# A change to a kernel

A Trainium2 kernel in Tile. Each change is traced through the code before it is run; then its result is given, and at the end why.

## The inputs

From the reference program:

~~~python
D_MODEL = 2048
BATCH = 1
SEQ = 256
DEPTH = 4
N_MIXERS = 4
N_SSD = (DEPTH + 3) // 4
N_FOX = (DEPTH + 2) // 4
N_MLA = (DEPTH + 1) // 4
N_S5 = DEPTH // 4
ALPHA = (2.0 * DEPTH) ** 0.25
BETA = (8.0 * DEPTH) ** -0.25
LN_EPS = 1e-5
RMS_EPS = 1e-6
Q_BLOCK = 128
SSD_EXPAND = 2
SSD_D_INNER = SSD_EXPAND * D_MODEL
SSD_HEADDIM = 64
SSD_HEADS = SSD_D_INNER // SSD_HEADDIM
SSD_GROUPS = 8
SSD_STATE = 128
SSD_CONV = 4
SSD_CHUNK = 128
SSD_CONV_DIM = SSD_D_INNER + 2 * SSD_GROUPS * SSD_STATE
SSD_IN_DIM = SSD_D_INNER + SSD_CONV_DIM + SSD_HEADS
DT_PROJ_SCALE = 0.1
FOX_HEADS = 16
FOX_HEAD_DIM = D_MODEL // FOX_HEADS
FOX_WIDTH = FOX_HEADS * FOX_HEAD_DIM
FOX_IN_DIM = 4 * FOX_WIDTH + FOX_HEADS
FGATE_PROJ_SCALE = 0.1
MLA_HEADS = 16
MLA_Q_RANK = 512
MLA_KV_RANK = 512
MLA_NOPE = 128
MLA_ROPE = 64
MLA_V = 128
MLA_WIDTH = MLA_HEADS * MLA_V
MLA_IN_DIM = MLA_Q_RANK + MLA_KV_RANK + MLA_ROPE + MLA_WIDTH
ROPE_BASE = 10000.0
S5_WIDTH = D_MODEL
S5_GROUP = 16
~~~

The reference program's inputs, by name, type and shape:

~~~text
x: float32 [1, 256, 2048]
positions: int32 [1, 256]
ln_g: float32 [4, 2048]
ln_b: float32 [4, 2048]
ssd_w_in: float32 [1, 2048, 10304]
ssd_conv_w: float32 [1, 4, 6144]
ssd_conv_b: float32 [1, 6144]
ssd_dt_bias: float32 [1, 64]
ssd_a_log: float32 [1, 64]
ssd_d: float32 [1, 64]
ssd_norm_w: float32 [1, 4096]
ssd_w_out: float32 [1, 4096, 2048]
fox_w_in: float32 [1, 2048, 8208]
fox_f_bias: float32 [1, 16]
fox_w_out: float32 [1, 2048, 2048]
mla_w_in: float32 [1, 2048, 3136]
mla_q_norm: float32 [1, 512]
mla_kv_norm: float32 [1, 512]
mla_w_q_up: float32 [1, 512, 3072]
mla_w_kv_up: float32 [1, 512, 4096]
mla_w_out: float32 [1, 2048, 2048]
s5_w_in: float32 [1, 2048, 4096]
s5_lambda_re: float32 [1, 128, 64]
s5_lambda_im: float32 [1, 128, 64]
s5_log_step: float32 [1, 128]
s5_b_re: float32 [1, 128, 64, 16]
s5_b_im: float32 [1, 128, 64, 16]
s5_c_re: float32 [1, 128, 16, 64]
s5_c_im: float32 [1, 128, 16, 64]
s5_d: float32 [1, 2048]
s5_w_glu: float32 [1, 2048, 2048]
s5_b_glu: float32 [1, 2048]
s5_w_out: float32 [1, 2048, 2048]
~~~

## The kernel

This version passes the check below. Parts that the changes do not touch are left out, as marked.

~~~python
import heapq
import math
from contextlib import ExitStack
import numpy as np
import concourse.bass as bass
import concourse.tile as tile
from concourse import mybir
from concourse.masks import make_identity
F32 = mybir.dt.float32
F32R = mybir.dt.float32r
I32 = mybir.dt.int32
AF = mybir.ActivationFunctionType
ALU = mybir.AluOpType
AX = mybir.AxisListType
PSUM = bass.MemoryType.PSUM
P = 128
T = 256
D = 2048
KB = D // P
ALPHA = 8.0 ** 0.25
LN_EPS = 1e-5
RMS_EPS = 1e-6
BIG = 3.0e38
RSQRT_SEED = float(0x5F3759DF)
class Core:
    def __init__(self, tc, ctx, A):
        self.tc, self.nc, self.A = tc, tc.nc, A
        nc = self.nc
        pool = lambda name, bufs=1, **kw: ctx.enter_context(tc.tile_pool(name=name, bufs=bufs, **kw))
# ... lines 30 to 33 left out
        self.ps = pool("ps", 4, space=PSUM)
        self.dp = pool("dram", 1, space=bass.MemoryType.DRAM)
        self.ident = self.cp.tile([P, P], F32, name="ident")
# ... lines 37 to 41 left out
    def defer(self, n, fn, prio=0):
        self.seq += 1
        heapq.heappush(self.queue, (self.now + n, prio, self.seq, fn))
    def tick(self):
        self.now += 1
        while self.queue and self.queue[0][0] <= self.now:
            self.behind(heapq.heappop(self.queue)[3])
    def behind(self, fn):
        if self.last is None:
            return fn()
        with self.tc.issue_after(self.last):
            return fn()
    def hook(self):
        if self.hooks:
            self.hooks.pop(0)()
    def load_small(self):
        self.s5_in = self.cp.tile([P, 3, 64], F32, name="s5_in")
        for i, n in enumerate(("s5_lre", "s5_lim", "s5_ls")):
            self.nc.sync.dma_start(self.s5_in[:, i], self.A[n])
    def load_res(self, src):
        self.hres = self.cp.tile([P, 2, D], F32, tag="hres", name="hres")
        self.nc.sync.dma_start(self.hres, src.rearrange("(t p) d -> p t d", p=P))
    def store_res(self):
        self.res_d = self.dp.tile([T, D], F32, name="res_d")
        self.nc.sync.dma_start(self.res_d.rearrange("(t p) d -> p t d", p=P), self.hres)
    def causal(self, pool):
        m = pool.tile([P, 2, P], F32, name="mask")
        self.nc.gpsimd.memset(m, 0.0)
        self.nc.gpsimd.affine_select(m, m, [[0, 2], [-1, P]], ALU.is_ge, BIG, base=0, channel_multiplier=1)
        return m
    def raw(self, shape, name):
        return self.wp.tile(shape, F32, tag="raw", bufs=7, name=name)
    def half(self, src, i, n=2048, spare=None):
# ... lines 75 to 78 left out
        r = self.raw([P, n // 2], "raw")
        cols = [slice(p * (n // 2 // parts), (p + 1) * (n // 2 // parts)) for p in range(parts)]
        for p, c in enumerate(cols):
            if p:
                self.loads.pop(0)()
            nc.sync.dma_start(r[:, c], src[:, i * (n // 2) + c.start:i * (n // 2) + c.stop])
        if spare:
            if len(spare) == 1:
                (pool, t, b), = spare
                both = pool.tile([P, 2, n // 2], F32R, tag=t, bufs=b, name=f"w_{t}")
                hi, lo = both[:, 0], both[:, 1]
            else:
                hi, lo = (pool.tile([P, n // 2], F32R, tag=t, bufs=b, name=f"w_{t}") for pool, t, b in spare)
        else:
            hi, lo = (self.wp.tile([P, n // 2], F32R, tag=t, bufs=4, name=t) for t in ("whi", "wlo"))
        for c in cols:
            nc.scalar.copy(hi[:, c], r[:, c])
            nc.vector.tensor_tensor(lo[:, c], r[:, c], hi[:, c], op=ALU.subtract)
        return hi, lo
    def mm3(self, ps, s, m, first, last):
        mm = self.nc.tensor.matmul
        mm(ps, s[0], m[0], start=first, stop=False)
        mm(ps, s[0], m[1], start=False, stop=False)
        self.last = mm(ps, s[1], m[0], start=False, stop=last).ins
    def acc(self, name="acc"):
        return self.ps.tile([P, 512], F32, tag="acc", bufs=4, name=name)
    def aux(self, name="aux"):
        return self.ps.tile([P, 512], F32, tag="aux", bufs=4, name=name)
    def proj_T_steps(self, src, hT, ps, m=P, order=range(KB)):
        mm = self.nc.tensor.matmul
        for i in range(2):
            w = self.half(src, i, KB * m)
            for j in range(8):
                kb = 8 * i + j
                hi, lo = (x[:, j * m:(j + 1) * m] for x in w)
                mm(ps, hi, hT[2][order[kb]], start=kb == 0, stop=False)
                self.last = mm(ps[:, 0], lo, hT[0][order[kb]], start=False, stop=kb == KB - 1).ins
                if j == 7:
                    self.tick()
                yield
    def proj_T3(self, src, hT, ps):
        for i in range(2):
            w = self.half(src, i)
            for j in range(8):
                kb = 8 * i + j
                self.mm3(ps, [x[:, j * P:(j + 1) * P] for x in w], [x[kb] for x in hT[0:2]], kb == 0, kb == KB - 1)
            self.tick()
    def proj_T(self, src, hT, out, m=P, order=range(KB)):
        ps = self.acc("pT")[0:m].rearrange("p (n t) -> p n t", n=2)
        for _ in self.proj_T_steps(src, hT, ps, m, order):
            pass
        self.nc.vector.tensor_reduce(out, ps.rearrange("p n t -> p t n"), AX.X, ALU.add)
    def proj_tok(self, srcs, aT, n=512, before=None, tail=None, spare=None):
        ps = [self.acc("pt0"), self.acc("pt1")]
        N = 2 * len(srcs)
        h = 0
        hooked = bool(self.hooks)
        while h < N:
            last = tail is not None and h == N - 8
            m = 8 if last else 1
            if hooked and h == 0:
                m = 4 + len(spare or ())
                self.hooks = self.hooks(m)
            if before is not None:
                before(h - N + 8)
            ws = [self.half(srcs[(h + i) // 2], (h + i) % 2, 4 * n, spare[i - 4] if m > 1 and i > 3 else None) for i in range(m)]
            runs = [(i, t) for t in range(2) for i in range(m)] if m > 1 else [(0, None)]
            for r, (i, t) in enumerate(runs):
                if hooked:
                    self.hook()
                if last and r in tail:
                    tail[r](ps)
                for j in range(2):
                    for tt in range(2) if t is None else (t,):
# ... lines 153 to 155 left out
                        self.mm3(ps[tt][:, :n], a, w, kb == 0, kb == 2 * N - 1)
                if m == 1 or r % 2:
                    self.tick()
            h += m
        assert not hooked or not self.hooks
        return ps
    def proj_Tk(self, srcs, aT):
        ps = [self.acc("pk0"), self.acc("pk1")]
        mm = self.nc.tensor.matmul
        n = len(srcs)
        for q, src in enumerate(srcs):
            for i in range(2):
                w = self.half(src, i)
                for j in range(2):
                    kb = 4 * q + 2 * i + j
                    a = [x[kb] for x in aT[0:2]]
                    for c in range(4):
                        o = ps[c // 2][:, (c % 2) * T:(c % 2 + 1) * T]
                        ws = [x[:, j * 512 + c * P:j * 512 + (c + 1) * P] for x in w]
                        end = kb == 4 * n - 1 and c % 2 == 1
                        mm(o, ws[0], a[0], start=kb == 0 and c % 2 == 0, stop=False)
                        mm(o, ws[0], a[1], start=False, stop=False)
                        self.last = mm(o, ws[1], a[0], start=False, stop=end).ins
                self.tick()
        return [ps[c // 2][:, (c % 2) * T:(c % 2 + 1) * T] for c in range(4)]
    def rsqrt(self, v, n, tag):
        nc = self.nc
        seed = self.tp.tile([P, n], I32, tag=tag + "s", name="seed")
        nc.vector.tensor_scalar(seed, v.bitcast(I32), -0.5, RSQRT_SEED, op0=ALU.mult, op1=ALU.add)
        cur = seed.bitcast(F32)
        for it in range(3):
            t = self.tp.tile([P, n], F32, tag=tag + "t", name="nt")
            y = self.tp.tile([P, n], F32, tag=tag + "y", name="ny", bufs=4)
# ... lines 189 to 193 left out
    def rsqrt_half(self, h, tag):
        nc = self.nc
        seed = self.tp.tile([P, 1], I32, tag=tag + "s", name="seed")
        nc.vector.tensor_scalar(seed, h.bitcast(I32), -0.5, RSQRT_SEED - 2.0 ** 22 - 2.0 ** 31, op0=ALU.mult, op1=ALU.add)
        cur = seed.bitcast(F32)
        for it in range(3):
            t = self.tp.tile([P, 1], F32, tag=tag + "t", name="nt")
            y = self.tp.tile([P, 1], F32, tag=tag + "y", name="ny", bufs=4)
            nc.vector.tensor_scalar(t, cur, cur, h, op0=ALU.mult, op1=ALU.mult)
            nc.vector.tensor_scalar(y, t, 1.5, cur, op0=ALU.subtract, op1=ALU.mult)
            cur = y
        return cur
    def softplus_neg_abs(self, x, n, rows, work):
        nc = self.nc
        a, e, z, s = (work[0:rows, i * n:(i + 1) * n] for i in range(4))
        z2 = a
        nc.scalar.activation(a, x, AF.Abs)
# ... lines 211 to 221 left out
    def new_hT(self):
        tiles = [self.hp.tile([P, 2, 4, T], F32R, tag=f"h{c}", name=f"h{c}") for c in range(4)]
        return tuple([tiles[k // 4][:, i, k % 4] for k in range(KB)] for i in (0, 1, slice(0, 2)))
    def new_yT(self, pool, n=KB):
        yh = [pool.tile([P, T], F32R, name=f"yh{k}") for k in range(n)]
        yl = [pool.tile([P, T], F32R, name=f"yl{k}") for k in range(n)]
        return yh, yl
    def first_hT(self):
        nc, A = self.nc, self.A
        hT = self.new_hT()
        def load(k, n=2):
            raw = self.raw([P, n, T], "xraw")
            nc.sync.dma_start(raw, A["xT"][:, k:k + n, :])
            for j in range(n):
                nc.scalar.copy(hT[0][k + j], raw[:, j])
                nc.vector.tensor_tensor(hT[1][k + j], raw[:, j], hT[0][k + j], op=ALU.subtract)
        self.loads = [lambda k=k: load(k, 1) for k in range(2)] + [lambda k=k: load(k) for k in range(2, KB, 2)]
        return hT
    def split(self, hi, lo, f):
        self.nc.scalar.copy(hi, f)
        self.nc.vector.tensor_tensor(lo, f, hi, op=ALU.subtract)
    def out_layer(self, li, parts, gb_tiles, spare, out=None):
        nc = self.nc
        V = nc.vector
        st = self.tp.tile([P, 2, 4, 6], F32, tag="bnst", name="bnst")
        gb, mean, nm, rs = [None] * 8, [None] * 2, [None] * 2, [None] * 2
        hT = tuple([None] * KB for _ in range(3))
        def resid(t, cb, ps):
            r = self.hres[:, t, cb * 512:(cb + 1) * 512]
            V.scalar_tensor_tensor(r, r, ALPHA, ps, op0=ALU.mult, op1=ALU.add)
            V.bn_stats(st[:, t, cb, :], r)
        def stats(t):
            mv = self.tp.tile([P, 2], F32, tag="mv", name="mv", bufs=2)
            V.bn_aggr(mv, st[:, t])
            mean[t] = self.tp.tile([P, 1], F32, tag="mean", name="mean")
            V.tensor_scalar(mean[t], mv[:, 0:1], -1.0, None, op0=ALU.mult)
            ve = self.tp.tile([P, 1], F32, tag="ve", name="ve")
            V.tensor_scalar(ve, mv[:, 1:2], LN_EPS, 0.5, op0=ALU.add, op1=ALU.mult)
            rs[t] = self.rsqrt_half(ve, "ln")
            nm[t] = self.tp.tile([P, 1], F32, tag="nm", name="nm")
            V.scalar_tensor_tensor(nm[t], mv[:, 0:1], -1.0, rs[t], op0=ALU.mult, op1=ALU.mult)
# ... lines 263 to 282 left out
        def turn(t, k0, nk):
            c = k0 // 4
            if t == 0 and k0 % 4 == 0:
                x = self.hp.tile([P, 2, 4, T], F32R, tag=f"h{c}", name=f"h{c}")
                for i, n in enumerate((0, 1, slice(0, 2))):
                    hT[i][4 * c:4 * c + 4] = [x[:, n, k] for k in range(4)]
                tiles.append(x)
            pt = self.aux("ptr")
            for j in range(nk):
                nc.tensor.transpose(pt[:, j * P:(j + 1) * P], self.hres[:, t, (k0 + j) * P:(k0 + j + 1) * P], self.ident)
            src = pt[:, 0:nk * P].rearrange("p (a b) -> p a b", a=nk)
            hi, lo = (tiles[c][:, i, k0 % 4:k0 % 4 + nk, t * P:(t + 1) * P] for i in range(2))
            nc.scalar.copy(hi, src)
            V.tensor_tensor(lo, src, hi, op=ALU.subtract)
        tiles = []
        def load_gb(k):
            if k < 0:
                return
            c, i = divmod(k, 2)
            if gb[k] is None:
                pool, tag, n, bufs = gb_tiles.pop(0)
                x = pool.tile([P, n, 512], F32, tag=tag, name=f"gb{k}", bufs=bufs)
                gb[k:k + n] = [x[:, e] for e in range(n)]
            nc.sync.dma_start(gb[k], self.A[("ln_g", "ln_b")[i]][li:li + 1, c * 512:(c + 1) * 512].to_broadcast([P, 512]))
        def first(ps):
            resid(0, 3, ps[0])
            stats(0)
            aside = (0, 0, 2, 2) if out is not None else (3,) * 4
            for c in range(4):
                norm(0, 4 * c, 4, aside[c])
        for cb in range(3):
            for t, ps in enumerate(parts(cb, before=load_gb if cb == 2 else None)):
                resid(t, cb, ps)
        tail = {8: first}
        if out is None:
            tail[13] = lambda ps: turn(0, 0, 4)
            tail[15] = lambda ps: turn(0, 4, 4)
        ps = parts(3, tail=tail, spare=spare)
# ... lines 321 to 330 left out
        def hooks(m):
            at = {2: ((0, 8, 4),), m // 2 + 1: ((0, 12, 4),), m: ((1, 0, 2), (1, 2, 2)), m + 1: ((1, 4, 4),), m + 3: ((1, 8, 4),), m + 5: ((1, 12, 4),)}
            return [lambda k=k: [turn(*a) for a in at.get(k, ())] for k in range(m + 6)]
        self.hooks = hooks
        return hT
    def attend(self, logits, V, h, finish, shift=None):
        nc = self.nc
        def soft():
            lg = logits()
            mx = self.lt.tile([P, 2], F32, tag="mx", name="mx")
            nc.vector.tensor_reduce(mx[:, 0:1], lg[:, 0:128], AX.X, ALU.max)
            nc.vector.tensor_reduce(mx[:, 1:2], lg[:, 128:384], AX.X, ALU.max)
            nb = self.lt.tile([P, 2], F32, tag="nb", name="nb")
# ... lines 344 to 348 left out
            sm = self.lt.tile([P, 2], F32, tag="sm", name="sm")
            pr = self.lt.tile([P, 384], F32, tag="pr", name="pr")
            nc.scalar.activation(pr[:, 0:128], lg[:, 0:128], AF.Exp, bias=nb[:, 0:1], accum_out=sm[:, 0:1])
            nc.scalar.activation(pr[:, 128:384], lg[:, 128:384], AF.Exp, bias=nb[:, 1:2], accum_out=sm[:, 1:2])
            rc = self.lt.tile([P, 2], F32, tag="rc", name="rc")
# ... lines 354 to 357 left out
        def turn(pr):
            pT = self.aux("pT")
            for d, s in ((0, 0), (1, 2), (2, 1)):
                nc.tensor.transpose(pT[:, d * P:(d + 1) * P], pr[:, s * P:(s + 1) * P], self.ident)
            pt = self.lt.tile([P, 384], F32, tag="pt", name="pt")
            nc.scalar.copy(pt, pT[:, 0:384])
            self.defer(1, lambda: values(pt), -2)
        def values(pt):
            o = self.aux("o")
            v = V()
            nc.tensor.matmul(o[:, 0:256], v[:, 0, h * P:(h + 1) * P], pt[:, 0:256], start=True, stop=False)
            nc.tensor.matmul(o[:, 128:256], v[:, 1, h * P:(h + 1) * P], pt[:, 256:384], start=False, stop=True)
            finish(o)
        return soft
def ssd(C, hT, out):
    nc, A = C.nc, C.A
    mm, tr = nc.tensor.matmul, nc.tensor.transpose
    G, E, NH = 8, 8, 64
    with C.tc.tile_pool(name="ssd", bufs=1) as sp, C.tc.tile_pool(name="ssd_c", bufs=1) as vp, C.tc.tile_pool(name="ssd_t", bufs=1) as tp:
        arena = C.cp.tile([P, 4096], F32, tag="hres", name="arena")
        small = {}
        for k, shape in (("cw", [P, 48, 4]), ("cb", [P, 48]), ("nw", [P, 32]), ("dtb", [NH, 1]), ("alog", [NH, 1])):
            small[k] = sp.tile(shape, F32, name=k)
        cw, cb, nw, dtb = (small[k] for k in ("cw", "cb", "nw", "dtb"))
        dsk = sp.tile([P, NH], F32, name="dsk")
        a = sp.tile([NH, 1], F32, name="a")
        upm = sp.tile([P, P], F32, name="upm")
        def setup():
            for k in small:
                nc.sync.dma_start(small[k], A["ssd_" + k])
            nc.sync.dma_start(dsk, A["ssd_d"].to_broadcast([P, NH]))
            nc.vector.tensor_scalar(cw, cw, 0.5, None, op0=ALU.mult)
            nc.vector.tensor_scalar(cb, cb, 0.5, None, op0=ALU.mult)
            nc.scalar.activation(a, small["alog"], AF.Exp)
            nc.vector.tensor_scalar(a, a, -1.0, None, op0=ALU.mult)
            nc.gpsimd.memset(upm, BIG)
            nc.gpsimd.affine_select(upm, upm, [[1, P]], ALU.is_ge, -BIG, base=0, channel_multiplier=-1)
        C.defer(4, setup)
        yT = C.new_yT(sp, 32)
        acsT = sp.tile([NH, T], F32, name="acsT")
        acs_d = C.dp.tile([NH, T], F32, name="acs_d")
        tok = sp.tile([P, 6, NH], F32, name="tok")
        dt_t, acs_t, dte, eacs = [tok[:, c] for c in range(2)], [tok[:, 2 + c] for c in range(2)], tok[:, 4], tok[:, 5]
        def bc(x, g):
            return x[:, g * E:(g + 1) * E, None].to_broadcast([P, E, 64])
        def heads(x):
            return x.rearrange("p (e f) -> p e f", e=E)
        def conv(src, ti, pool_tag, bufs):
            u = vp.tile([P, T], F32, tag="u", name="u", bufs=2)
            C.proj_T(src, hT, u)
            c = vp.tile([P, T], F32, tag="conv", name="conv", bufs=2)
            nc.scalar.activation(c, u, AF.Identity, bias=cb[:, ti:ti + 1], scale=cw[:, ti, 3:4])
            for k in range(1, 4):
                nc.vector.scalar_tensor_tensor(c[:, k:], u[:, 0:T - k], cw[:, ti, 3 - k:4 - k], c[:, k:], op0=ALU.mult, op1=ALU.add)
            r = vp.tile([P, T], F32, tag=pool_tag, name=pool_tag, bufs=bufs)
            nc.scalar.activation(r, c, AF.Tanh)
            nc.vector.scalar_tensor_tensor(r, r, 1.0, c, op0=ALU.add, op1=ALU.mult)
            return r
        def decays():
# ... lines 417 to 425 left out
            for c in range(2):
                cs = slice(c * P, (c + 1) * P)
                nc.vector.tensor_tensor_scan(acsT[:, cs], one, x[:, cs], 0.0, op0=ALU.mult, op1=ALU.add)
            nc.scalar.dma_start(acs_d, acsT)
            nc.scalar.activation(x[:, 0:P], acsT[:, 0:P], AF.Exp, bias=acsT[:, P - 1:P], scale=-1.0)
            C.defer(2, lambda: turn_decays(dtT, x))
        def turn_decays(dtT, x):
            tps = C.aux("tps")
            for i, src in enumerate((dtT[:, 0:P], dtT[:, P:], acsT[:, 0:P], acsT[:, P:], x[:, 0:P])):
                tr(tps[:, i * NH:(i + 1) * NH], src, C.ident[0:NH, 0:NH])
            nc.vector.tensor_copy(tok[:, 0:5], tps[:, 0:5 * NH].rearrange("p (a b) -> p a b", a=5))
            nc.scalar.activation(eacs, acs_t[1], AF.Exp)
            decay_load(0)
            C.defer(1, lambda: decay(0))
        seg = arena[:, 0:2048].rearrange("p (e c l) -> p e c l", e=E, c=2)
        def decay_load(g):
            src = acs_d[g * E:(g + 1) * E, :].rearrange("e l -> (e l)")[None, :]
            nc.gpsimd.dma_start(arena[:, 0:2048], src.to_broadcast([P, 2048]))
        def decay(g):
            for e in range(E):
                for c in range(2):
                    s = acs_t[c][:, g * E + e:g * E + e + 1]
                    nc.vector.scalar_tensor_tensor(seg[:, e, c], seg[:, e, c], s, upm, op0=ALU.subtract, op1=ALU.min)
                if e % 2:
                    x = arena[:, (e - 1) * T:(e + 1) * T]
                    nc.scalar.activation(x, x, AF.Exp)
        def group(g):
# ... lines 453 to 463 left out
            S = {}
            def scores():
                cbp = C.aux("cbp")
                for c in range(2):
                    cs = slice(c * P, (c + 1) * P)
                    mm(cbp[:, cs], bT[:, cs], cT[:, cs], start=True, stop=True)
                tr(cbp[:, 256:384], bT[:, 0:P], C.ident)
                S["btok"] = vp.tile([P, P], F32, tag="btok", name="btok")
                nc.scalar.copy(S["btok"], cbp[:, 256:384])
                for e in range(0, E, 4):
                    m4 = arena[:, e * T:(e + 4) * T].rearrange("p (e x) -> p e x", e=4)
                    nc.vector.tensor_tensor(m4, m4, cbp[:, None, 0:256].to_broadcast([P, 4, 256]), op=ALU.mult)
            C.defer(3 if g else 6, scores)
            xp = []
            def turn_x(k, xc):
                if k == 0:
                    xp.extend((C.aux("xp0"), C.aux("xp1")))
                for c in range(2):
                    tr(xp[c][:, k * P:(k + 1) * P], xc[:, c * P:(c + 1) * P], C.ident)
                if k == 3:
                    inputs()
            def inputs():
                xs = S["xs"] = [tp.tile([P, 512], F32, tag=f"xs{c}", name=f"xs{c}") for c in range(2)]
                xdt = S["xdt"] = [tp.tile([P, 512], F32, tag=f"xdt{c}", name=f"xdt{c}") for c in range(2)]
                xdd = S["xdd"] = tp.tile([P, 512], F32, tag="xdd", name="xdd")
                for c in range(2):
                    nc.scalar.copy(xs[c], xp[c])
                    nc.vector.tensor_tensor(heads(xdt[c]), heads(xp[c]), bc(dt_t[c], g), op=ALU.mult)
                nc.gpsimd.tensor_tensor(heads(xdd), heads(xdt[0]), bc(dte, g), op=ALU.mult)
                for c in range(2):
                    nc.gpsimd.tensor_tensor(heads(xs[c]), heads(xs[c]), bc(dsk, g), op=ALU.mult)
                C.defer(1, within)
            def gate(c):
                xs = S["xs"]
                nc.gpsimd.tensor_tensor(xs[c], xs[c], zs[:, c], op=ALU.mult)
                nc.scalar.activation(S["off"], xs[c], AF.Square, accum_out=S["sq"][:, c:c + 1])
            def within():
                xs, xdt = S["xs"], S["xdt"]
                yd = [C.aux("yd0"), C.aux("yd1")]
                for c in range(2):
                    for e in range(E):
                        mm(yd[c][:, e * 64:(e + 1) * 64], seg[:, e, c], xdt[c][:, e * 64:(e + 1) * 64], start=True, stop=True)
                sps = C.aux("sps")
                mm(sps, S["btok"], S["xdd"], start=True, stop=True)
                st = S["st"] = tp.tile([P, 512], F32, tag="st", name="st")
                nc.scalar.copy(st, sps)
                S["sq"] = tp.tile([P, 2], F32, tag="sq", name="sq")
                S["off"] = tp.tile([P, 512], F32, tag="xdd", name="off")
                for c in range(2):
                    nc.vector.tensor_tensor(xs[c], yd[c], xs[c], op=ALU.add)
                gate(0)
                C.defer(1, across)
            def across():
                xs, off, sq = S["xs"], S["off"], S["sq"]
                ops = C.aux("ops")
                mm(ops, cT[:, P:], S["st"], start=True, stop=True)
                nc.vector.tensor_tensor(heads(off), heads(ops), bc(eacs, g), op=ALU.mult)
                nc.gpsimd.tensor_tensor(xs[1], xs[1], off, op=ALU.add)
                gate(1)
                ms = tp.tile([P, 2], F32, tag="ms", name="ms")
                nc.vector.tensor_scalar(ms, sq, 1.0 / 512, 4 * RMS_EPS, op0=ALU.mult, op1=ALU.add)
                rs = C.rsqrt(ms, 2, "gr")
                for c in range(2):
                    nc.scalar.activation(xs[c], xs[c], AF.Copy, scale=rs[:, c:c + 1])
                C.defer(6, turn_y)
                if g == G - 1:
                    C.load_res(A["x"])
            def turn_y():
                xs = S["xs"]
                for half in range(2):
                    pt = C.aux("ypt")
                    for j in range(2):
                        for c in range(2):
                            k0 = (2 * half + j) * P
                            tr(pt[:, j * T + c * P:j * T + (c + 1) * P], xs[c][:, k0:k0 + P], C.ident)
                    for j in range(2):
                        kb = 4 * g + 2 * half + j
# ... lines 541 to 551 left out
def fox(C, hT, out):
    nc, A = C.nc, C.A
    H = 16
    pool = C.tc.tile_pool
    with pool(name="fox", bufs=1) as fp, pool(name="fox_t", bufs=2) as tp, \
            pool(name="s5q", bufs=1) as pq, pool(name="fox_w", bufs=1) as wp, pool(name="s5p", bufs=1) as pp:
        C.lt = tp
        mask = C.causal(fp)
        V = [fp.tile([P, 2, 512], F32, tag=f"V{g}", name=f"V{g}") for g in range(4)]
        def v_strip(cb):
            ps = C.proj_tok([A["fox_v"][cb, q] for q in range(4)], hT, spare=[((wp, "y3l", 1), (wp, "w", 1))])
            for t in range(2):
                nc.scalar.copy(V[cb][:, t], ps[t])
        v_strip(0)
        fb = fp.tile([H, 1], F32, name="fb")
        nc.sync.dma_start(fb, A["fox_fb"])
        x, lf, one = V[2][0:H, 0, 0:T], V[2][0:H, 0, T:], V[2][0:H, 1, 0:T]
# ... lines 569 to 573 left out
        cum = fp.tile([H, T], F32, name="cum")
        nc.vector.tensor_tensor_scan(cum, one, lf, 0.0, op0=ALU.mult, op1=ALU.add)
        cum_d = C.dp.tile([H, T], F32, name="cum_d")
        nc.sync.dma_start(cum_d, cum)
        cq = fp.tile([P, H, 2], F32, name="cq")
        def turn_cum():
            cps = C.acc("cps")
            for t in range(2):
                nc.tensor.transpose(cps[:, t * H:(t + 1) * H], cum[:, t * P:(t + 1) * P], C.ident[0:H, 0:H])
            nc.vector.tensor_copy(cq, cps[:, 0:2 * H].rearrange("p (t h) -> p h t", t=2))
# ... lines 584 to 594 left out
        def load_ck(h):
            if h < H:
                cks[h] = tp.tile([P, 2, P], F32, tag="ck", name="ck", bufs=3)
                nc.sync.dma_start(cks[h].rearrange("p a b -> p (a b)"), cum_d[h:h + 1, :].to_broadcast([P, T]))
        def head(h):
            ck = cks.pop(h)
            load_ck(h + 1)
            ckm = tp.tile([P, 2, P], F32, tag="ckm", name="ckm")
# ... lines 603 to 607 left out
            for nm in ("fox_q", "fox_k"):
                s = tp.tile([P, T], F32, tag=nm, name=nm)
# ... lines 610 to 612 left out
            def logits():
                lps = C.aux("lps")
                mm = nc.tensor.matmul
                mm(lps[:, 0:128], q[:, 0:128], k[:, 0:128], start=True, stop=True)
                mm(lps[:, 128:256], q[:, 128:256], k[:, 128:256], start=True, stop=True)
                mm(lps[:, 256:384], q[:, 128:256], k[:, 0:128], start=True, stop=True)
                lg = tp.tile([P, 384], F32, tag="lg", name="lg")
                nc.vector.scalar_tensor_tensor(lg[:, 0:256], lps[:, 0:256], sc, ckm.rearrange("p a b -> p (a b)"),
                                               op0=ALU.mult, op1=ALU.subtract)
                nc.vector.scalar_tensor_tensor(lg[:, 256:384], lps[:, 256:384], sc, ck[:, 0, :], op0=ALU.mult, op1=ALU.subtract)
                return lg
            def finish(o):
                if h % 4 == 0:
                    g = h // 4
                    for i, tag in enumerate((f"V{g - 1}" if g else "y0h", f"y{g}l")):
                        t = (wp if tag == "y3l" else fp).tile([P, 4, T], F32R, tag=tag, name=f"y{g}{i}")
                        yT[i][h:h + 4] = [t[:, n] for n in range(4)]
                y = tp.tile([P, T], F32, tag="yf", name="yf")
                nc.vector.scalar_tensor_tensor(y, o[:, 0:T], 0.5, th, op0=ALU.mult, op1=ALU.mult)
                C.split(yT[0][h], yT[1][h], y)
            C.defer(2, C.attend(logits, lambda: V[h // 4], h % 4, finish, shift=cq[:, h, :]))
            z = tp.tile([P, T], F32, tag="z", name="z", bufs=1)
            C.proj_T(A["fox_z"][h], hT, z)
            th = tp.tile([P, T], F32, tag="th", name="th")
# ... lines 637 to 646 left out
TWO_PI = 2.0 * math.pi
PI_A = 6.28125
PI_B = round((TWO_PI - PI_A) * 2.0 ** 21) / 2.0 ** 21
PI_C = float(np.float32(TWO_PI - PI_A - PI_B))
ROUND = 1.5 * 2.0 ** 23
PI_MAX = 3.1415925
def reduce_angle(nc, r, k, ang):
    nc.vector.tensor_scalar(k, ang, 1.0 / TWO_PI, ROUND, op0=ALU.mult, op1=ALU.add)
    nc.vector.tensor_scalar(k, k, ROUND, None, op0=ALU.subtract)
    nc.vector.scalar_tensor_tensor(r, k, -PI_A, ang, op0=ALU.mult, op1=ALU.add)
    nc.vector.scalar_tensor_tensor(r, k, -PI_B, r, op0=ALU.mult, op1=ALU.add)
    nc.vector.scalar_tensor_tensor(r, k, -PI_C, r, op0=ALU.mult, op1=ALU.add)
    nc.vector.tensor_scalar(r, r, PI_MAX, -PI_MAX, op0=ALU.min, op1=ALU.max)
def mla(C, hT, out):
    nc, A = C.nc, C.A
    H, R, NR = 16, 64, 512
    mm = nc.tensor.matmul
    with C.tc.tile_pool(name="mla", bufs=1) as mp, C.tc.tile_pool(name="mla_w", bufs=1) as wp, C.tc.tile_pool(name="mla_t", bufs=2) as tp:
        C.lt = tp
        mask = C.causal(mp)
        pos_i = mp.tile([P, 2], I32, name="pos_i")
        nc.sync.dma_start(pos_i, A["pos"])
        frq = mp.tile([P, 32], F32, name="frq")
        nc.sync.dma_start(frq, A["inv_freq"])
        qn = mp.tile([P, 2, 4], F32, name="qn")
        nc.sync.dma_start(qn, A["mla_nT"])
        pos = mp.tile([P, 2], F32, name="pos")
        nc.vector.tensor_copy(pos, pos_i)
        ang = mp.tile([P, 2, 32], F32, name="ang")
        for t in range(2):
            nc.vector.tensor_scalar(ang[:, t], frq, pos[:, t:t + 1], None, op0=ALU.mult)
        red = mp.tile([P, 2, 32], F32, name="red")
        kk = mp.tile([P, 2, 32], F32, name="kk")
        reduce_angle(nc, red, kk, ang)
        sin = mp.tile([P, 2, 32], F32, name="sin")
        cos = mp.tile([P, 2, 32], F32, name="cos")
        nc.scalar.activation(sin, red, AF.Sin)
        half_pi = mp.tile([P, 1], F32, name="half_pi")
# ... lines 685 to 687 left out
        def rope(dst, src, t, n):
            c = cos[:, t, None, :].to_broadcast([P, n, 32])
            s = sin[:, t, None, :].to_broadcast([P, n, 32])
            u = tp.tile([P, 8, 32], F32, tag="ru", name="ru")[:, 0:n]
            v = tp.tile([P, 8, 32], F32, tag="rv", name="rv")[:, 0:n]
# ... lines 693 to 695 left out
            u = tp.tile([P, 8, 32], F32, tag="ru", name="ru")[:, 0:n]
            v = tp.tile([P, 8, 32], F32, tag="rv", name="rv")[:, 0:n]
# ... lines 698 to 700 left out
        lat = mp.tile([P, 2, 2 * NR + R], F32, tag="lat", name="lat")
# ... lines 702 to 707 left out
        sq = mp.tile([P, 4], F32, name="sq")
        for t in range(2):
            for l in range(2):
                junk = tp.tile([P, NR], F32, tag="qr", name="junk")
                nc.scalar.activation(junk, lat[:, t, l * NR:(l + 1) * NR], AF.Square, accum_out=sq[:, 2 * t + l:2 * t + l + 1])
        ms = mp.tile([P, 4], F32, name="ms")
# ... lines 714 to 720 left out
        for l in range(2):
            hi, lo = ([t[:, k] for k in range(4)] for t in (mp.tile([P, 4, T], F32R, tag=f"l{n}{l}", name=f"l{n}{l}") for n in "hl"))
            for half in range(2):
                pt = C.aux("latp")
                for j in range(2):
                    for t in range(2):
                        k0 = l * NR + (2 * half + j) * P
                        nc.tensor.transpose(pt[:, j * T + t * P:j * T + (t + 1) * P], lat[:, t, k0:k0 + P], C.ident)
                for j in range(2):
                    kb = 2 * half + j
                    src, w = pt[:, j * T:(j + 1) * T], qn[:, l, kb:kb + 1]
                    nc.scalar.activation(hi[kb], src, AF.Copy, scale=w)
                    nc.vector.scalar_tensor_tensor(lo[kb], src, w, hi[kb], op0=ALU.mult, op1=ALU.subtract)
            latT.append((hi, lo))
        kr = mp.tile([P, 2, 2, R], F32, name="kr")
        kpe = mp.tile([P, T], F32, name="kpe")
        kps = C.aux("kps")
        for t in range(2):
            rope(kr[:, t, 0:1], lat[:, t, None, 2 * NR:], t, 1)
# ... lines 740 to 742 left out
        zs = [(wp if g == 3 else mp).tile([P, 4, T], F32, tag=f"zs{g}", name=f"zs{g}", bufs=1) for g in range(4)]
        zs = [zs[h // 4][:, h % 4] for h in range(H)]
        for h in range(H):
            C.proj_T(A["mla_z"][h], hT, zs[h])
            th = tp.tile([P, T], F32, tag="th", name="th")
            nc.scalar.activation(th, zs[h], AF.Tanh, scale=0.5)
            nc.vector.scalar_tensor_tensor(zs[h], th, 1.0, zs[h], op0=ALU.add, op1=ALU.mult)
        qpe = mp.tile([P, 8, T], F32, tag="lat", name="qpe")
        for s in range(2):
            ps = C.proj_tok([A["mla_qr"][s, 0]], latT[0])
            for t in range(2):
                qr = tp.tile([P, 8, R], F32, tag="qr", name="qr")
                rope(qr, ps[t].rearrange("p (a b) -> p a b", a=8), t, 8)
                pt = C.aux("qrp")
                for k in range(4):
                    nc.tensor.transpose(pt[:, k * P:(k + 1) * P], qr[:, 2 * k:2 * k + 2].rearrange("p a b -> p (a b)"), C.ident)
# ... lines 759 to 761 left out
        BLOCKS = ((0, 0, 0), (1, 1, 1), (2, 1, 0))
        def part(t):
            return slice(t * P, (t + 1) * P)
        def logits2(h, q, k, lg):
            lps = [C.aux("lps0"), C.aux("lps1")]
            for i in range(2):
                for d, qt, kt in BLOCKS:
                    mm(lps[i][:, part(d)], q[i][:, part(qt)], k[i][:, part(kt)], start=d == 0, stop=False)
            for d, qt, kt in BLOCKS:
                for i, m in ((0, 0), (1, 1), (0, 1), (1, 0)):
                    rows, out = slice(64 * i, 64 * i + 64), slice(64 * m, 64 * m + 64)
                    mm(lps[i][out, part(d)], qpe[rows, h // 2, qt * P + 64 * m:qt * P + 64 * m + 64], kpe[rows, part(kt)],
                       start=False, stop=d == 2)
            for i in range(2):
                t = lg[i] = tp.tile([P, 384], F32, tag="lg", name="lg")
# ... lines 777 to 779 left out
        def head(h, lg, V):
            def finish(o):
                y = tp.tile([P, T], F32, tag="yf", name="yf")
                nc.vector.scalar_tensor_tensor(y, o[:, 0:T], 0.5, zs[h], op0=ALU.mult, op1=ALU.mult)
                C.split(yT[0][h], yT[1][h], y)
            return C.attend(lambda: lg[h % 2], lambda: V[0], h % 4, finish)
        def pair(h, q, k, V):
            lg = {}
            logits2(h, q, k, lg)
            head(h, lg, V)()
            C.defer(1, head(h + 1, lg, V))
        for g in range(4):
            qs, ks, Vs = [], [], []
            for nm, l, dst in (("mla_qn", 0, qs), ("mla_kn", 1, ks)):
                for c, ps in enumerate(C.proj_Tk([A[nm][g, 0]], latT[l])):
                    s = tp.tile([P, T], F32, tag=nm, name=nm, bufs=5)
# ... lines 796 to 799 left out
            V = wp.tile([P, 2, 512], F32, tag="Vg", name="Vg", bufs=2)
# ... lines 801 to 808 left out
def s5_params(C, sp, sq):
    nc, A = C.nc, C.A
    V, G = nc.vector, nc.gpsimd
    M, Ad, Sb = ALU.mult, ALU.add, ALU.subtract
    NJ = 64
    C.W_d = C.dp.tile([4, 2, P, 2, 512], F32, name="W_d")
    C.P_d = C.dp.tile([4, P, 4, 2, 4, 64], F32, name="P_d")
    C.K_d = C.dp.tile([4, 2, 2, 16, 2, 4, 112], F32, name="K_d")
    C.A_d = C.dp.tile([P, 4, 2, 2, NJ], F32, name="A_d")
    work = [sp.tile([P, 8, NJ], F32, tag="st", name="work", bufs=2) for _ in range(2)]
    lre, lim, ls, k, r, pm, ki, ar, ai, e1, er, sn, cs, u = (work[i // 8][:, i % 8] for i in range(14))
    qr, qi = sp.tile([P, NJ], F32, name="qr"), sp.tile([P, NJ], F32, name="qi")
    lre, lim, ls = (C.s5_in[:, i] for i in range(3))
    s2k, ki = ki, ki.bitcast(I32)
    def expm1(x):
        V.tensor_scalar(x, x, -88.1, 88.8, op0=ALU.max, op1=ALU.min)
        V.tensor_scalar(k, x, 1.0 / math.log(2.0), ROUND, op0=M, op1=Ad)
        V.tensor_scalar(k, k, ROUND, None, op0=Sb)
        V.scalar_tensor_tensor(r, k, -LN2_HI, x, op0=M, op1=Ad)
        V.scalar_tensor_tensor(r, k, -LN2_LO, r, op0=M, op1=Ad)
        V.tensor_scalar(pm, r, 1.0 / 5040, None, op0=M)
        for f in (720, 120, 24, 6, 2, 1):
            V.scalar_tensor_tensor(pm, pm, 1.0 / f, r, op0=Ad, op1=M)
        V.tensor_scalar(ki, k, 127.0, 2.0 ** 23, op0=Ad, op1=M)
# ... lines 833 to 861 left out
    pw = sq.tile([P, 5, 2, NJ], F32, name="pw")
# ... lines 863 to 892 left out
    powers = [sp.tile([P, 2, 2, 2, NJ], F32, tag="pn", name="at", bufs=3) for _ in range(2)]
    for n in range(4):
        at = powers[n // 2][:, n % 2]
# ... lines 896 to 911 left out
    bd = [sq.tile([P, 4, 2, 32], F32, name=f"bd{n}") for n in range(2)]
    kt = [sq.tile([P, 112], F32, name=f"kt{n}") for n in range(2)]
    eye, skip = sq.tile([P, 16], F32, name="eye"), sq.tile([P, 16], F32, name="skip")
# ... lines 915 to 920 left out
    def turn(n, st, pn, d):
        wp = C.aux("wp").rearrange("p (q b c f) -> p q b c f", q=2, b=2, c=2)
        for qq in range(2):
            for c in range(2):
                nc.tensor.transpose(wp[:, qq, :, c, :], st[:, c, 2 * qq:2 * qq + 2].rearrange("p e s i -> p (e s i)"), C.ident)
        wt = sp.tile([P, 512], F32, tag="wt", name="wt", bufs=2)
        nc.scalar.copy(wt, wp.rearrange("p q b c f -> p (q b c f)"))
        kp = C.aux("kp")
        for c in range(2):
            for e in range(2):
# ... lines 931 to 939 left out
    def store_k(n):
        ft, gh = n // 4, n % 4
        for e in range(2):
            nc.scalar.dma_start(C.K_d[ft, gh // 2, e, :, gh % 2].rearrange("i b f -> b i f"), kt[n % 2][64 * e:64 * e + 64])
    bcs = {}
    def load_bc(n):
        if n < 16:
            bcs[n] = sq.tile([P, 4, 4, 16], F32, tag="bc", name="bc", bufs=4)
            G.dma_start(bcs[n], A["s5_bc"][n])
# ... lines 949 to 954 left out
    for n in range(16):
        if n > 1:
            store_k(n - 2)
        if turns:
            turns()
        js = slice(4 * n, 4 * n + 4)
        bc = bcs.pop(n)
        load_bc(n + 2)
        bre, bim, cre, cim = (bc[:, i] for i in range(4))
        q = lambda x: x[:, js, None].to_broadcast([P, 4, 16])
        bb = sq.tile([P, 2, 4, 16], F32, tag="bb", name="bb")
        t0 = sq.tile([P, 4, 5, 16], F32, tag="t0", name="t0")
        t1 = sq.tile([P, 4, 5, 16], F32, tag="t1", name="t1")
# ... lines 968 to 974 left out
        for b in range(2):
            rows = slice(64 * b, 64 * b + 64)
            G.tensor_copy(d[rows, :, :, 16 * b:16 * b + 16], bb[rows].rearrange("p c j i -> p j c i"))
        def outer(dst, re, im, nk, up):
            L = lambda c: pw[:, 0:nk, c, js].rearrange("p k j -> p j k")[:, :, :, None].to_broadcast([P, 4, nk, 16])
            X = lambda x: x[:, :, None, :].to_broadcast([P, 4, nk, 16])
# ... lines 981 to 991 left out
        st = sp.tile([P, 2, 4, 4, 16], F32, tag="st", name="wn", bufs=2)
        outer(st, bb[:, 0], bb[:, 1], 4, True)
        pn = sp.tile([P, 2, 4, 5, 16], F32, tag="pn", name="pn", bufs=3)
        outer(pn, cre, cim, 5, False)
        C.pool_last = G.dma_start(C.P_d[n // 4, :, n % 4], pn[:, :, :, 1:5].rearrange("p c j r i -> p c j (r i)")).ins
# ... lines 997 to 1002 left out
def s5(C, hT, out):
    nc, A = C.nc, C.A
    mm, tr = nc.tensor.matmul, nc.tensor.transpose
    L, NC = 4, 64
    if C.W_d is None:
        C.load_small()
        with C.tc.tile_pool(name="s5p", bufs=1) as pp:
            for _ in s5_params(C, pp, pp):
                pass
    with C.tc.tile_pool(name="s5", bufs=1) as sp, C.tc.tile_pool(name="s5_w", bufs=1) as wp, C.tc.tile_pool(name="s5_t", bufs=1) as tp:
        bg = sp.tile([P, KB], F32, name="bg")
        nc.sync.dma_start(bg, A["s5_bgT"])
        nc.vector.tensor_scalar(bg, bg, 0.5, None, op0=ALU.mult)
        a4 = sp.tile([P, 4, 2, 2, 4, 16], F32, tag="a4s", name="a4s")
        nc.sync.dma_start(a4.rearrange("p n k c f j -> p (n k c f j)"), C.A_d.rearrange("p n k c j -> p (n k c j)"))
        PIECE, FIRST, SIZE = (0, 1, 1, 2), (0, 1, 3), (1, 2, 1)
        X = [None] * 3
        uX, U, UN = {}, {}, {}
        def mats(src):
            t = wp.tile([P, 1024], F32, tag="mats", name="mats", bufs=3)
            nc.gpsimd.dma_start(t, src)
            return t
        def shifts(ft, h2):
            t = wp.tile([P, 848], F32, tag="mats", name="shifts", bufs=3)
            for e in range(2):
                src = C.K_d[ft, h2, e].rearrange("i g b f -> i (g b f)")
                src = bass.AP(src.tensor, src.offset, [[16, L], list(src.ap[0]), [1, 848]])
                nc.gpsimd.dma_start(t[64 * e:64 * e + 64], src)
            return t
        def scan(pc):
# ... lines 1033 to 1036 left out
            def mac(dst, src, n, w):
# ... lines 1038 to 1040 left out
                t = wp.tile([P, 2, 512], F32, tag="sc", name="sc", bufs=1)
                size = 2 * fj * (w or 1)
                t0, t1 = ((t[:, i, 0:size].rearrange("p (c j m) -> p c j m", c=2, m=w) if w else
                           t[:, i, 0:size].rearrange("p (c j) -> p c j", c=2)) for i in range(2))
# ... lines 1045 to 1067 left out
        def u_strip(ft):
            both = UN[ft] = sp.tile([P, 2, 1024], F32, tag=f"xu{ft}", name=f"xu{ft}")
            x = uX[ft] = both[:, 0].rearrange("p (s q c) -> p s q c", s=L, q=4)
            srcs = [A["s5_u"][ft, q] for q in range(4)]
            def put(gq, ps):
                nc.scalar.copy(x[:, :, gq].rearrange("p s (k m) -> p s k m", k=4), ps.rearrange("p (m k s) -> p s k m", k=4, s=L))
            if C.hooks:
                xt = wp.tile([P, 2, 512], F32, tag="sc", name="xt", bufs=1)
# ... lines 1076 to 1078 left out
                def turn0():
                    for a in range(2):
                        ua = C.aux("ua")
                        for i in range(2):
                            for t in range(2):
                                gq = 2 * a + i
                                tr(ua[:, i * T + t * P:i * T + (t + 1) * P], xt[:, t, gq * P:(gq + 1) * P], C.ident)
                        for i in range(2):
                            put(2 * a + i, ua[:, i * T:(i + 1) * T])
                    C.defer(1, lambda: turn1(ft, x))
# ... lines 1089 to 1095 left out
        def turn1(ft, x):
            w = [mats(C.W_d[ft, h2].rearrange("p g f -> p (g f)")).rearrange("p (g q b c f) -> p g q b c f", g=2, q=2, b=2, c=2)
                 for h2 in range(2)]
            ut = wp.tile([P, 2, 8, L, 16], F32, tag="ut", name="ut")
            for hq in range(2):
                tp1 = C.aux("tp1")
                for s in range(L):
                    tr(tp1[:, (L - 1 - s) * P:(L - s) * P], x[:, s, 2 * hq:2 * hq + 2].rearrange("p a c -> p (a c)"), C.ident)
                src = tp1.rearrange("p (s g i) -> p s g i", s=L, g=8)
                nc.scalar.copy(ut[:, hq].rearrange("p g s i -> p s g i"), src)
            C.defer(1, lambda: turn2(ft, ut, w))
        def turn2(ft, ut, w):
            un = U[ft] = UN[ft][:, 1].rearrange("p (g a c) -> p g a c", g=4, a=4)
            for hq in range(2):
                tp2 = C.aux("tp2")
                for g in range(4):
                    tr(tp2[:, g * P:(g + 1) * P], ut[:, hq, 2 * g:2 * g + 2].rearrange("p e s i -> p (e s i)"), C.ident)
                nc.scalar.copy(un[:, :, 2 * hq:2 * hq + 2].rearrange("p g a c -> p g (a c)"), tp2.rearrange("p (g c) -> p g c", g=4))
            for h2 in range(2):
                C.defer(1 + h2, lambda h2=h2: enter(ft, h2, un, w[h2]))
        def enter(ft, h2, un, w):
            pc = PIECE[ft]
            if X[pc] is None:
                pool, tag = ((sp, "XA"), (C.cp, "hres"), (sp, "XC"))[pc]
                X[pc] = pool.tile([P, 2, SIZE[pc], 16, NC], F32, tag=tag, name=f"X{pc}")
# ... lines 1121 to 1144 left out
        def advance(share=SCAN_US):
            budget[0] = min(budget[0] + share, 2 * share)
            while budget[0] > 0 and len(done) < len(scans):
                us = next(scans[len(done)], None)
                if us is not None:
                    budget[0] -= us
                    continue
                pc = len(done)
                done.append(pc)
            if len(done) < 3:
                C.defer(1, advance)
        zs = [sp.tile([P, 4, T], F32, tag=f"zs{k}", name=f"zs{k}") for k in range(4)]
        zs = [zs[k // 4][:, k % 4] for k in range(KB)]
        def z_tile(kb):
            zps = C.acc("zps")[:, 0:T]
            C.proj_T3(A["s5_z"][kb], hT, zps)
            th = tp.tile([P, T], F32, tag="th", name="th", bufs=3)
            nc.scalar.activation(th, zps, AF.Tanh, scale=0.5)
            nc.vector.scalar_tensor_tensor(zs[kb], th, 1.0, zps, op0=ALU.add, op1=ALU.mult)
# ... lines 1164 to 1166 left out
        def y_load(k):
            ft, h2 = divmod(k, 2)
            tm = shifts(ft, h2)
            src = C.P_d[ft].rearrange("p h c j f -> p h (c j f)")[:, 2 * h2:2 * h2 + 2]
            if ft < 3:
                pm = mats(src)
            else:
                if h2 == 0:
                    rest.append(sp.tile([P, 2, 1024], F32, tag="XA", name="mats3"))
                pm = rest[0][:, h2]
                nc.gpsimd.dma_start(pm, src)
            held.append((k, C.now, tm, pm.rearrange("p (g c q e f) -> p g c q e f", g=2, c=2, q=2, e=2)))
        def outputs():
            k, since, tm, pm = held[0]
            wait = 4 if k == 6 else 5 if k == 7 else 3
            if C.now >= since + wait and (k > 5 or PIECE[k // 2] in done):
                held.pop(0)
                if k < 5:
# ... lines 1185 to 1197 left out
        def finish():
            if len(done) < 3:
                return C.defer(1, finish)
            for h2 in range(2):
                y_far(3, h2, rest[1 + h2])
        def y_near(ft, h2, tm):
            if h2 == 0:
                ys[ft] = wp.tile([P, 4, 4, NC], F32, tag="ys", name="ys")
# ... lines 1206 to 1233 left out
        def back1(ft, ys):
            yt = wp.tile([P, 2, L, 8, 16], F32, tag="ut", name="yt")
            for hq in range(2):
                yp2 = C.aux("yp2")
                for g in range(4):
                    tr(yp2[:, g * P:(g + 1) * P], ys[:, g, 2 * hq:2 * hq + 2].rearrange("p a c -> p (a c)"), C.ident)
                src = yp2.rearrange("p (g r i) -> p g r i", g=8, r=L)
                nc.scalar.copy(yt[:, hq].rearrange("p r g i -> p g r i"), src)
            C.defer(1, lambda: back2(ft, yt))
        def back2(ft, yt):
            y4 = sp.tile([P, 2, 4, T], F32R, tag=f"xu{ft}", name=f"y4{ft}")
            for hq in range(2):
# ... lines 1246 to 1249 left out
                for a in range(2):
# ... lines 1251 to 1253 left out
                    g = tp.tile([P, T], F32, tag="gl", name="gl", bufs=2)
# ... lines 1255 to 1265 left out
        for kb in range(KB):
            s = tp.tile([P, T], F32, tag="th", name="sg", bufs=3)
            C.proj_T(A["s5_glu"][kb], (yh, yl, yb), s, order=order)
            nc.scalar.activation(s, s, AF.Tanh, bias=bg[:, kb:kb + 1], scale=0.5)
            y = tp.tile([P, T], F32, tag="th", name="yg", bufs=3)
# ... lines 1271 to 1278 left out
SCAN_US = 2.2
LAT_STRIPS = (364, 362, 362)
LAYERS = {0: ssd, 1: fox, 2: mla, 3: s5}
def body(tc, A, out, layers=(0, 1, 2, 3)):
    nc = tc.nc
    with ExitStack() as ctx:
        C = Core(tc, ctx, A)
        hT = C.first_hT()
        if layers[0] != 0:
            C.load_res(A["x"])
        C.W_d = None
        for n, li in enumerate(layers):
            hT = LAYERS[li](C, hT, out if n == len(layers) - 1 else None)
def t_blocks(w, m=P):
    K, Cn = w.shape
    return np.ascontiguousarray(w.reshape(K // P, P, Cn // m, m).transpose(2, 1, 0, 3).reshape(Cn // m, P, K // P * m))
def k_blocks(w, n=512):
    K, Cn = w.shape
    return np.ascontiguousarray(w.reshape(K // 512, 4, P, Cn // n, n).transpose(3, 0, 2, 1, 4).reshape(Cn // n, K // 512, P, 4 * n))
def prep(inp):
# ... lines 1299 to 1339 left out
    o["inv_freq"] = np.ascontiguousarray(np.tile(frq[None].astype(np.float32), (P, 1)))
# ... lines 1341 to 1347 left out
    def pairs(a):
        r = a.shape[2:]
        a = a.reshape((2, 2, 16, 2, 64) + r)
        return np.ascontiguousarray(np.moveaxis(a, (1, 4, 2, 0, 3), (0, 1, 2, 3, 4)).reshape((P, 64) + r))
# ... lines 1352 to 1356 left out
def kernel(**inputs):
    import concourse.bacc as bacc
    from concourse.bass_utils import run_bass_kernel_spmd
    nc = bacc.Bacc("TRN2", target_bir_lowering=False, num_devices=1)
    arrays = {f"in_{k}": v for k, v in prep(inputs).items()}
    A = {k[3:]: nc.dram_tensor(k, v.shape, mybir.dt.from_np(v.dtype), kind="ExternalInput").ap() for k, v in arrays.items()}
    out = nc.dram_tensor("out", (T, D), F32, kind="ExternalOutput").ap()
    with tile.TileContext(nc) as tc:
        body(tc, A, out)
    r = run_bass_kernel_spmd(nc, [arrays], core_ids=[0])
    return r.results[0]["out"].reshape(1, T, D)
~~~

## The check

Each version is built for the chip and then run in the instruction-level simulator with its race detector on. The run must end, and the outputs must be finite and agree with the reference within bounds. A version can fail by a data race, a semaphore race, a deadlock, NaN or inf, wrong values, a read of memory that it has not written, or a refusal by the build. The simulator fills memory that was never written with NaN and refuses most reads of bytes that still belong to an earlier tile. Tile gives a tile its slot at its first write; tiles of one tag take their slots in the order in which the code first writes them, while other ready work may be reordered; a deadlock over slots is found when the kernel is built.

## Change 1, to the kernel above

~~~diff
--- before.py
+++ after.py
@@ -499,11 +499,13 @@
                 nc.scalar.activation(S["off"], xs[c], AF.Square, accum_out=S["sq"][:, c:c + 1])
             def within():
                 xs, xdt = S["xs"], S["xdt"]
-                yd = [C.aux("yd0"), C.aux("yd1")]
-                for c in range(2):
-                    for e in range(E):
-                        mm(yd[c][:, e * 64:(e + 1) * 64], seg[:, e, c], xdt[c][:, e * 64:(e + 1) * 64], start=True, stop=True)
-                sps = C.aux("sps")
+                sps, yd, yk = C.aux("sps"), [C.aux("yd0"), C.aux("yd1")], C.aux("yk")
+                lo, hi = slice(0, 64), slice(64, P)
+                for e in range(E):
+                    f = slice(e * 64, e * 64 + 64)
+                    for c in range(2):
+                        for ps, rows, cols in ((yd[c][lo], lo, lo), (yk[(lo, hi)[c]], hi, hi), (yd[c][hi], lo, hi)):
+                            mm(ps[:, f], seg[rows, e, c, cols], xdt[c][rows, f], start=True, stop=True)
                 mm(sps, S["btok"], S["xdd"], start=True, stop=True)
                 st = S["st"] = tp.tile([P, 512], F32, tag="st", name="st")
                 nc.scalar.copy(st, sps)
@@ -511,6 +513,7 @@
                 S["off"] = tp.tile([P, 512], F32, tag="xdd", name="off")
                 for c in range(2):
                     nc.vector.tensor_tensor(xs[c], yd[c], xs[c], op=ALU.add)
+                    nc.vector.tensor_tensor(xs[c][hi], yk[(lo, hi)[c]], xs[c][hi], op=ALU.add)
                 gate(0)
                 C.defer(1, across)
             def across():
~~~

### Trace

1. The diff, hunk by hunk.
- Hunk 1, `within()`: a new PSUM tile `yk` (tag "aux", `bufs=4`, [128, 512] fp32, one bank); `sps` is now named first. The 16 full matmuls (K=128, M=128, N=64) become 8 × 2 × 3 = 48 matmuls with K=64, M=64, N=64, sliced by `lo` = 0:64 and `hi` = 64:128, loop order e outer, c inner. Reads `seg` (in `arena`) and `xdt[c]`; writes `yd[0]`, `yd[1]`, `yk`.
- Hunk 2: one VectorE add per c, `xs[c][hi] += yk[(lo, hi)[c]]`, reading PSUM `yk` and SBUF `xs[c]`.

2. Is the dropped block zero? `seg[:, e, c]` is the stationary operand: partition p is the source position (contraction), column j the output position. `upm` is memset to BIG, then `affine_select(upm, upm, [[1, P]], ALU.is_ge, -BIG, base=0, channel_multiplier=-1)` keeps BIG where j − p ≥ 0 and fills −BIG elsewhere. `decay` takes `min` with `upm` and applies Exp, so entries with j < p become exp(−3e38) = 0, and `scores` multiplies them by finite `cbp`. The three new blocks as (rows, cols) are (lo, lo), (hi, hi), (lo, hi). The missing one is (hi, lo): p in 64..127, j in 0..63, always j < p. It is zero, so outputs 0..63 need only (lo, lo) and outputs 64..127 need (lo, hi) + (hi, hi).

3. The matmuls by hand. For e=0, f=0:64:
- c=0: yd0[0:64] from rows lo, cols lo; yk[0:64] from rows hi, cols hi; yd0[64:128] from rows lo, cols hi.
- c=1: yd1[0:64] rows lo; yk[64:128] rows hi, cols hi; yd1[64:128] rows lo, cols hi.
e=4 writes columns 256:320, e=7 columns 448:512, bytes 1792..2047 of the bank. Every yd and yk tile is covered on 128 partitions × 512 columns before the adds read it. `seg[rows, e, c, cols]` is [64, 64], `xdt[c][rows, f]` is [64, 64], both starting at the same partition, 0 or 64. Output starts are 0 or 64. The Trainium skill, "TensorE: Matmul & The Clock Gate", puts the row position at the operands' start partition and the column position at the output's start, each at 0/32/64/96. Tiles used: (0,0), (0,64), (64,0), (64,64); all legal.

4. Do two row tiles write one bank? The Trainium skill, "PSUM — Partial Sum Buffer", warns that different row tiles may not access the same bank at once, while different column tiles may. `yd[c][lo]` and `yd[c][hi]` both come from `rows = lo`. Both halves of `yk` come from `rows = hi`. So each tile sees one row tile only, and three live tiles hold three separate banks. The full-array `mm(sps, ...)` goes to a fourth tile. A later or earlier full-array write into a reused bank is behind the release of the old tile, which depends on that tile's VectorE or ScalarE readers, and those wait for the matmuls. No bank has two row tiles in flight.

5. Written-bits. Every new matmul has `start=True, stop=True`; nothing accumulates in PSUM. Each one clears bits in its bank and quadrants, leaves the data of earlier columns, and overwrites its own 64 columns. The c=1 write to yk[64:128] touches quadrants 2–3, the c=0 write quadrants 0–1. The sum of (lo, hi) and (hi, hi) is made on VectorE instead.

6. The added adds. For c=0: `tensor_tensor(xs[0][64:128], yk[0:64], xs[0][64:128])`; yk[0:64] holds the (hi, hi) block of chunk 0, output positions 64..127, added to xs[0] rows 64..127. For c=1: yk[64:128] into xs[1][64:128]. Values match step 2. One PSUM input each, as allowed. For c=0 the inputs start at different partitions: PSUM at 0, SBUF at 64. The Trainium skill, "VectorE: DVE Perf Modes", defines both the hang case and the NCC_IBIR297 refusal on the start partitions of the SBUF inputs; here there is one SBUF input, and its held-instruction model tracks start quadrants per memory. Input and output of SBUF both start at 64, 64 partitions wide. Neighbours on VectorE: the preceding `xs[c] = yd[c] + xs[c]` writes the same tile, a read-after-write that Tile tracks on `xs[c]`; `gate(0)` on GpSimd reads `xs[0]` after both adds. All `yk` reads are on VectorE; ScalarE reads only `sps`.

7. Slots: does a fourth "aux" tile deadlock? First writes in code order: yd0 (e=0, c=0, first), yk (second), yd1 (c=1), sps (after the loop). That is four tiles for `bufs=4`, against three before. For the four to be live at once, all four slots must come free from earlier "aux" tiles. The pool stays at 4 acc + 4 aux banks.
- xp0, xp1: last readers are in `inputs()` (`nc.scalar.copy(xs[c], xp[c])`, the `xdt` multiply), traced one tick before `within`.
- cbp: readers are the `btok` copy and the `m4` multiplies in `scores`, which produce the `seg` that `within` reads.
- Previous group's `ops`: read by the `off` multiply in `across`. `ypt`: its readers follow the transposes inside `turn_y`; those lines are left out, and `pt` is a local of that function. `tps`: read at once by `tensor_copy(tok...)`.
`within` runs as one deferred call, so no other `C.aux` falls between its four. Releases: sps by `nc.scalar.copy(st, sps)`, yd and yk by the adds in the same call. The adds also need `xs[c]` from GpSimd's `dsk` multiply in `inputs()`, which needs no aux slot. Next users: `ops` one tick later, then `ypt` in `turn_y`, the next group's `cbp`, and its xp0/xp1, which are held from k=0 to k=3. Could next xp be open during `within`? The next `turn_x(0)` needs the next group's conv tiles, each a `proj_T` of two ticks, while `within` fires one tick after `inputs()`. The scheduling lines of `group` are left out; the printed defer of 1 places `within` ahead of them.

8. Removed block: the 16 old matmuls carried waits on `seg` and `xdt`, and held back the next `decay_load` write to `arena`. The new matmuls read the same tiles, so Tile draws the same edges; seg[hi, e, c, lo] is now unread by TensorE, and its last accessor, the `m4` multiply, still precedes the reload as a tracked write. SBUF use is unchanged.

9. Weighing. The omitted block is zero by the mask, row tiles are kept to separate banks, no group accumulates, and four tiles fit four slots with all earlier holders releasable. The riskiest new access is `yk[lo]` read beside `xs[0][hi]`, closed by `yk` being PSUM so that only one SBUF input exists; next is the full use of `bufs=4`, closed by `C.defer(1, within)` after `inputs()`. The version should pass; a build refusal or slot deadlock is the remaining lesser risk.

Verdict before the run: it passes the check (chance of passing: 80 in 100).

### Result

The version passed the check.

## Why change 1 passed

A near version failed with a data race:

~~~text
PsumBankConflict: PSUM bank conflict (core 0): PE WRITE(yd1_899) and the earlier PE WRITE(yd1_899) both use PSUM bank 6, partitions 64-95, and nothing orders them: the earlier instruction is PE instruction #409 and engine PE is only synchronized with PE instructions through #374. PSUM collision: two Tensor Engine matmuls from different row tiles (stationary operands at SBUF partitions 64 and 0, tiling mode 64x64) write the same PSUM bank quadrant (partitions 64-127 and 64-127) without ordering. The PE array runs different row tiles of one tiling mode concurrently; on trn2 this is NRT error 1004 (PSUM_COLLISION) at 4 or more fp32 columns per matmul and silently wrong sums at 1-2 columns.
[cut]
~~~

From that version to this one:

~~~diff
--- before.py
+++ after.py
@@ -500,11 +500,11 @@
             def within():
                 xs, xdt = S["xs"], S["xdt"]
-                yd = [C.aux("yd0"), C.aux("yd1")]
-                for first in range(2):
-                    for e in range(E):
-                        for c, k, m in ((first, 0, 0), (first, 0, 1), (1 - first, 1, 1)):
-                            rows, out, f = (slice(64 * i, 64 * i + 64) for i in (k, m, e))
-                            mm(yd[c][out, f], seg[rows, e, c, out], xdt[c][rows, f], start=m == 0 or (first == 0 and e == 0), stop=m == 0 or (first == 1 and e == E - 1))
-                sps = C.aux("sps")
+                sps, yd, yk = C.aux("sps"), [C.aux("yd0"), C.aux("yd1")], C.aux("yk")
+                lo, hi = slice(0, 64), slice(64, P)
+                for e in range(E):
+                    f = slice(e * 64, e * 64 + 64)
+                    for c in range(2):
+                        for ps, rows, cols in ((yd[c][lo], lo, lo), (yk[(lo, hi)[c]], hi, hi), (yd[c][hi], lo, hi)):
+                            mm(ps[:, f], seg[rows, e, c, cols], xdt[c][rows, f], start=True, stop=True)
                 mm(sps, S["btok"], S["xdd"], start=True, stop=True)
                 st = S["st"] = tp.tile([P, 512], F32, tag="st", name="st")
@@ -514,4 +514,5 @@
                 for c in range(2):
                     nc.vector.tensor_tensor(xs[c], yd[c], xs[c], op=ALU.add)
+                    nc.vector.tensor_tensor(xs[c][hi], yk[(lo, hi)[c]], xs[c][hi], op=ALU.add)
                 gate(0)
                 C.defer(1, across)
~~~

The place most open to a fault is the split of the K=128 matmuls into 64×64 tiles. Outputs 64..127 need two contributions, from rows `lo` and from rows `hi`, and these are different row tiles. Step 4 of the trace gives the page's rule that different row tiles may not access one bank at once, and the near version's message puts it more narrowly: different row tiles of one tiling mode may not write the same PSUM bank quadrant without ordering.

The near version sent both contributions into `yd[c][out, f]`: `(first, 0, 1)` and `(1 - first, 1, 1)` both have m=1. So `yd1` partitions 64-127 were written from stationary operands at partition 64 (pass first=0) and partition 0 (pass first=1). The message reports that pair: "SBUF partitions 64 and 0", bank 6, unordered on PE.

The passing version closes this with `(yk[(lo, hi)[c]], hi, hi)`. Rows `hi` write only `yk`, rows `lo` write only `yd[c]`, and each live tile has its own bank. The sum moves to `tensor_tensor(xs[c][hi], yk[(lo, hi)[c]], xs[c][hi], op=ALU.add)`. The omitted block (rows `hi`, cols `lo`) is zero under `upm` as long as the `cbp` values that multiply it are finite. Four "aux" tiles fill `bufs=4` exactly, and the build accepted that. A chip run of either version: not run.

The trace in hindsight. Step 4 decided it: here each PSUM tile is written by one row tile, so no bank quadrant takes unordered writes from two row tiles, the rule the near version broke. Its counts hold: 8 × 2 × 3 = 48 matmuls, columns 448:512 at bytes 1792..2047, four "aux" tiles against three. The remark in step 6 that ScalarE reads only `sps` holds for PSUM tiles alone: in `gate(0)` ScalarE also reads `xs[0]` in SBUF. Step 7 rested on left-out lines of `group` and `turn_y` for which "aux" tiles were still held; the build raised no slot deadlock, which settles that doubt. The build also accepted the c=0 add of step 6, with PSUM `yk` from partition 0 and SBUF `xs[0]` from 64; its behaviour on a chip is not run.

To carry over. When a K=128 matmul is split into 64-row tiles, list for each PSUM tile the start partitions of the stationary operands that write it. Give each row tile its own PSUM tile, add the parts outside TensorE, and recount the tag's live tiles against `bufs`.
